# A change to a kernel

A Trainium2 kernel in raw Bass. Each change is traced through the code before it is run; then its result is given, and at the end why.

## The inputs

From the reference program:

~~~python
D_MODEL = 1024
BATCH = 1
SEQ = 256
DEPTH = 1
D_MIX = D_MODEL
N_HEADS_A = 8
HEAD_DIM_A = 64
DIL_CONFIGS = ((128, 1), (512, 4), (2048, 16))
Q_BLOCK = 128
N_HEADS_B = 8
QK_NOPE = 64
QK_ROPE = 32
V_DIM = 64
Q_LORA = 384
KV_LORA = 256
ROPE_BASE = 10000.0
D_FF = 2816
CONV_WIDTH = 3
EPS = 1e-6
NEG = -1e30
WIDTH_A = N_HEADS_A * HEAD_DIM_A
WIDTH_B = N_HEADS_B * V_DIM
IN_SIZES = (WIDTH_A, WIDTH_A, WIDTH_A, Q_LORA, KV_LORA, QK_ROPE)
D_IN = sum(IN_SIZES)
SPLIT_POINTS = tuple(int(v) for v in np.cumsum(IN_SIZES)[:-1])
DEPTH_2 = 4
N_MIXERS = 3
GRID_W = 64
CONV_WIDTH_2 = 31
NAT_HEADS = 16
NAT_HEAD_DIM = D_MODEL // NAT_HEADS
NAT_MAX_KH = 8
NAT_KW = 16
RET_HEADS = 4
RET_KEY_DIM = D_MODEL // RET_HEADS
RET_VAL_DIM = 2 * RET_KEY_DIM
RET_CHUNK = 128
RET_ROPE_BASE = 10000.0
FFN_DIM = ((8 * D_MODEL // 3 + 127) // 128) * 128
FFN_CONV_WIDTH = 3
N_CONV_LAYERS = (DEPTH_2 + 2) // 3
N_NAT_LAYERS = (DEPTH_2 + 1) // 3
N_RET_LAYERS = DEPTH_2 // 3
def setup_inputs(seed=0):
    out = dict(first_inputs(seed))
    for name, value in second_inputs(seed + 1).items():
        if name != "x":
            out[name + "_2"] = value
    return out
def setup_inputs(seed=0):
    import zlib
    import numpy as np
    out = dict(_drawn_inputs(seed))
    spreads = {}
    factors = {'norm1_g_2': 3.119,
     'norm2_g_2': 2.817,
     'conv_b_in_2': 4.588,
     'conv_ln_g_2': 4.291,
     'conv_ln_b_2': 4.737,
     'nat_q_norm_g_2': 8.0,
     'nat_k_norm_g_2': 8.0,
     'nat_rpb_2': 27.493,
     'ret_gn_g_2': 23.667,
     'ffn_dw_b_2': 2.773}
    for name, (base, spread) in spreads.items():
        noise = np.random.default_rng([zlib.crc32(name.encode()), seed]).standard_normal(out[name].shape)
        drawn = base * np.exp(spread * noise) if base else spread * noise
        out[name] = __import__('jax').numpy.asarray(drawn.astype(out[name].dtype))
    for name, factor in factors.items():
        out[name] = (out[name] * factor).astype(out[name].dtype)
    return out
~~~

## The kernel

This version passes the check below. Parts that the changes do not touch are left out, as marked.

~~~python
import math
import numpy as np
import concourse.bass as bass
from concourse import mybir
from collections import Counter
from contextlib import ExitStack
F32 = mybir.dt.float32
F32R = mybir.dt.float32r
ACT = mybir.ActivationFunctionType
ALU = mybir.AluOpType
AX = mybir.AxisListType
P = 128
S = 256
D = 1024
DT = D // P
CH = 2048
RING = 3
# ... lines 18 to 22 left out
HB, NOPE, ROPE = 8, 64, 32
SCALE_B = (NOPE + ROPE) ** -0.5
QL, KL = 384, 256
NH, NHD = 16, 64
GW, KW = 64, 16
VW = NHD + 1
# ... lines 29 to 99 left out
        for at, part in ((0, re), (REST, im), (32, swapped_im), (32 + REST, swapped_re)):
# ... lines 101 to 119 left out
def dilated_bias():
# ... lines 121 to 127 left out
    for h in range(HA):
        slope = 2.0 ** (-8.0 * (h + 1) / HA)
        out[:, h] = (-slope * dist + log_count).reshape(2, P, S).transpose(1, 0, 2)
    return out.reshape(P, -1)
def window_bias(rpb):
    col = np.arange(GW)
# ... lines 134 to 136 left out
    out = np.empty((2, GW, NH, 6, GW), np.float32)
    for r in range(2):
        out[r] = np.where(inside[None, None], rpb[:, 5 - r:11 - r][:, :, at], np.float32(NEG)).transpose(2, 0, 1, 3)
# ... lines 140 to 146 stand in the diff
    FIRST = CA["half_ones"]
    EARLY = PA["norm1_g_2"]
    HALF, QUARTER = CH // 2, CH // 4
    widths, loads, first_chunk = [], [], {}
    for name in stages:
# ... lines 152 to 154 left out
    widths.append(CH)
    loads.append(CH)
# ... lines 157 to 160 left out
    with ExitStack() as ctx:
        def sb(name, shape, dt=F32):
            return ctx.enter_context(nc.sbuf_tensor(name, shape, dt))
        def sem(name):
            return ctx.enter_context(nc.semaphore(name))
        raw = sb("raw", [P, RING, CH])
        w_hi = sb("w_hi", [P, RING, CH], F32R)
        w_lo = sb("w_lo", [P, RING, CH], F32R)
        x = sb("x", [P, 2, D])
        h_hi = sb("h_hi", [P, 16, S], F32R)
        h_lo = sb("h_lo", [P, 16, S], F32R)
        par = sb("par", [P, NP_])
        cst = sb("cst", [P, NC_])
        hn = sb("hn", [P, 2, S])
# ... lines 175 to 197 left out
        bank = [ctx.enter_context(nc.psum_tensor(f"bank{i}", [P, 512], F32)) for i in range(8)]
        stat = bank[7]
        DOWN0 = 3
        ORDER = (0, 2, 1, 3)
        raw_full = [sem(f"raw_full{i}") for i in range(RING)]
# ... lines 203 to 209 stand in the diff
        x_ready = sem("x_ready")
        gain_loaded = sem("gain_loaded")
        piece_sq, v_ready, turned = sem("piece_sq"), sem("v_ready"), sem("turned")
        root_diag, row_sum, row_done = sem("root_diag"), sem("row_sum"), sem("row_done")
# ... lines 214 to 218 left out
        hn_done, hhi_done, hlo_done = sem("hn_done"), sem("hhi_done"), sem("hlo_done")
# ... lines 220 to 250 left out
        def x_piece(q):
            return x[:, q // 2, (q % 2) * 512:(q % 2 + 1) * 512]
        def sum_at(q):
            return ss[:, 2 * (q % 2) + q // 2:2 * (q % 2) + q // 2 + 1]
        def turn_bank(n):
            return bank[DOWN0 + ORDER[n]]
# ... lines 257 to 287 left out
        def region(off, *dims):
            n = int(np.prod(dims))
            assert off + n <= ARENA, (off, n)
            v = arena[:, off:off + n]
            if len(dims) == 2:
                v = v.rearrange("p (a b) -> p a b", a=dims[0])
            return v
        sc_buf = region(0, 3, 512)
        pt_buf = region(1536, 2, 512)
        y_tok = region(2560, 2, D)
        A0 = 4608
        qk_a = region(A0, 8, S)
        v_a = region(A0 + 2048, 2, HA * VW)
        lat = region(A0 + 3088, 6, S)
        q_b = region(A0 + 4624, HB, S)
        k_b = region(A0 + 6672, HB, S)
# ... lines 304 to 309 stand in the diff
        lin = region(0, 2, 512)
        up_n = region(1536, 2, 512)
        u32 = region(1024, 2, S)
        xs = region(2560, 2, D)
        glu_in = region(0, 2, 512)
        glu_out = region(1024, 2, GROUP)
        wave = region(1536, 2, 512)
        y_conv = region(2560, 2, D)
        y_norm = region(0, 2, D)
# ... lines 319 to 345 left out
        block = ctx.enter_context(nc.Block())
        @block.sync
        def _(sp):
# ... lines 349 to 363 stand in the diff
            uneven = max([c + 1 for c in range(n_chunks) if loads[c] != CH] + [RING])
            start = -(-uneven // RING)
            end = n_chunks // RING
            for c in range(RING, start * RING):
                load(c)
            with sp.Fori(start, end) as i:
                for s in range(RING):
                    sp.wait_ge(lo_done, i * RING + (s - RING + 1))
                    sp.dma_start(raw[:, s, :], wstream[bass.ds(i * RING + s, 1)].rearrange("a p n -> (a p) n"))\
# ... lines 373 to 383 stand in the diff
            nc.gpsimd.memset(hn[:, 0, 0:P], 0.0).then_inc(idle_set, 1)
            def spread(rows, i):
                return bass.AP(tensor=rows.tensor, offset=rows[i:i + 1, 0:1].offset, ap=[[0, P], [1, D]])
            def conv_tables(j):
                nc.gpsimd.memset(wave_rest, 0.0).then_inc(rest_cleared, 1)
                k["cleared"] += 1
                pool.dma_start(tap_table, taps_in).then_inc(conv_loaded, 16)
                for b in range(3):
                    pool.dma_start(tap_rows[32 * b:32 * b + 32, :], conv_rows_in[j, 0:32, :]).then_inc(conv_loaded, 16)
                rows = bass.AP(tensor=conv_rows_in.tensor, offset=conv_rows_in[j, 32:33, 0:1].offset, ap=[[0, P], [1, 2 * D]])
                pool.dma_start(bias_row, rows).then_inc(conv_loaded, 16)
                pool.wait_ge(rest_cleared, k["cleared"])
                for at in (2 * REST, 32 + 2 * REST):
                    pool.dma_start(wave_rest[at:at + 1, :], conv_rows_in[j, 34:35, :]).then_inc(conv_loaded, 16)
# ... lines 398 to 400 left out
            def bias_table():
                ones_columns(v_n)
                for n in range(4):
                    part = slice(n * NH * 6 * GW // 4, (n + 1) * NH * 6 * GW // 4)
                    pool.dma_start(t_n[:, part], window_in[:, part]).then_inc(rpb_loaded, 16)
            def low_parts(c, piece, first_half=False):
                pool.wait_ge(hi_done, c + 1)
                pool.wait_ge(lo_done, c)
                for at in range(0, HALF if first_half else widths[c], piece):
                    part = slice(at, at + piece)
# ... lines 411 to 416 stand in the diff
                c0 = first_chunk[name]
                if name == "mix":
                    k["sq"] += 3
                    ones_columns(v_a)
                    ones_columns(v_b)
                    for h in range(HA):
                        if h == 2:
                            pool.wait_ge(hlo_done, DT + 5)
                        if h >= 4:
                            pool.wait_ge(biased, bias_count(h - 4))
                        pool.dma_start(bias_slot(h), bias_in[:, h * 512:(h + 1) * 512]).then_inc(bias_full[h % 4], 16)
                    for c in (17, 18, 19):
                        low_parts(c0 + c, 512)
                    pool.wait_ge(hlo_done, 2 * DT + 5)
                    pool.dma_start(post_gain, spread(gains_in, 0)).then_inc(gain_loaded, 16)
                if name == "ffn0":
                    pool.wait_ge(x_ready, 4)
                    pool.dma_start(post_gain, spread(gains_in, 1)).then_inc(gain_loaded, 16)
                if name.startswith("conv") and c0 == 0:
                    conv_tables(int(name[4:]))
                if name == "nat":
                    if c0 == 0:
                        bias_table()
                    for n in range(8):
# ... lines 441 to 443 left out
                        nc.gpsimd.tensor_tensor(lo, sq[:, g % 2, :], hi.bitcast(F32), ALU.subtract).then_inc(sq_lo_done, 1)
# ... lines 445 to 451 left out
                if name == "ret":
                    for c in range(8):
# ... lines 454 to 456 left out
                        nc.gpsimd.tensor_tensor(dst[:, 0, :], a[:, 0:S], b[:, S:2 * S], ALU.subtract).then_inc(rot_p, 1)
# ... lines 458 to 460 left out
                if after and after[0].startswith("conv"):
                    if k["x"]:
                        pool.wait_ge(x_ready, k["x"])
# ... lines 464 to 470 left out
        def _(act):
# ... lines 472 to 480 left out
            def half_hi_of(c, half):
                w = widths[c] // 2
                part = slice(half * w, half * w + w)
# ... lines 484 to 502 left out
            def split_h(tiles, silu=None):
                for i, t in enumerate(tiles):
                    act.wait_ge(hn_done, k["hn"] + 1)
# ... lines 506 to 510 left out
                    nc.scalar.activation(h_hi[:, t, :], h, ACT.Copy).then_inc(hhi_done, 1)
                    k["hn"] += 1
                    k["slot"] += 1
            def evac(c, dst, src, scale=1.0):
                act.wait_ge(chunk_used, c + 1)
                nc.scalar.activation(dst, src, ACT.Copy, scale=scale).then_inc(evac_done, 1)
# ... lines 517 to 538 left out
            def token_root():
                k["v"] += 1
                act.wait_ge(v_ready, k["v"])
                nc.scalar.activation(tok_y[:, :], tok_v[:, :], ACT.Abs_reciprocal_sqrt).then_inc(ars_done, 1)
            def x_squares(pieces):
                for n in pieces:
                    q = ORDER[n]
                    if k["x"]:
                        act.wait_ge(x_ready, k["x"] - 3 + n)
                    else:
                        act.wait_ge(x_loaded, 16)
                    nc.scalar.activation(xs_piece(q), x_piece(q), ACT.Square, accum_out=sum_at(q)).then_inc(piece_sq, 1)
# ... lines 551 to 577 stand in the diff
                token_root()
                split_hi(c0 + 2)
                if then:
                    then()
# ... lines 582 to 585 left out
                nc.scalar.activation(rs_row[:, :], stat[:, 0:S], ACT.Copy).then_inc(row_done, 1)
# ... lines 587 to 622 left out
            def turned_hi(group, gain):
# ... lines 624 to 626 left out
                for t in range(2):
                    part = src[:, t * S:(t + 1) * S]
# ... lines 629 to 891 left out
        def _(dve):
            k = Counter()
            slot_free = [0, 0]
            def split_lo(c, second=False):
                if c >= n_chunks or c in second_chunks and not second:
                    return
                w, s = widths[c], c % RING
                dve.wait_ge(hi_done, c + 1)
                if c - 1 in pool_lows:
                    dve.wait_ge(lo_done, c)
                nc.vector.tensor_tensor(w_lo[:, s, 0:w], raw[:, s, 0:w], w_hi[:, s, 0:w].bitcast(F32), ALU.subtract)\
                         .then_inc(lo_done, 1)
# ... lines 904 to 932 left out
            def normalize(sources, by_root=True):
                def lo(i):
                    slot, n_hhi, n_lo, t = pending[i]
                    dve.wait_ge(hhi_done, n_hhi)
                    nc.vector.tensor_tensor(h_lo[:, t, :], hn[:, slot, :], h_hi[:, t, :].bitcast(F32), ALU.subtract)\
                             .then_inc(hlo_done, 1)
                pending = []
                for i, (view, gain, t) in enumerate(sources):
                    slot = k["slot"] % 2
                    if slot_free[slot]:
                        dve.wait_ge(hlo_done, slot_free[slot])
# ... lines 944 to 956 left out
            def token_root(eps=None, between=None):
                v, y, t = tok_v[:, :], tok_y[:, :], tok_t[:, :]
                if k["newton"]:
                    dve.wait_ge(newton, k["newton"])
                dve.wait_ge(piece_sq, k["psq"] + 3)
                if eps is None:
                    nc.vector.tensor_scalar(v, ss[:, 0:2], 1.0 / D, EPS, ALU.mult, ALU.add).then_inc(newton, 1)
                else:
                    nc.vector.scalar_tensor_tensor(v, ss[:, 0:2], 1.0 / D, eps, ALU.mult, ALU.add).then_inc(newton, 1)
                k["psq"] += 4
                if between:
                    between()
                dve.wait_ge(piece_sq, k["psq"])
                dve.wait_ge(newton, k["newton"] + 1)
                nc.vector.scalar_tensor_tensor(v, ss[:, 2:4], 1.0 / D, v, ALU.mult, ALU.add).then_inc(v_ready, 1)
                k["newton"] += 1
                newton_steps()
            def newton_steps():
# ... lines 975 to 979 left out
                nc.vector.scalar_tensor_tensor(t, t, -0.5, v, ALU.mult, ALU.mult).then_inc(newton, 1)
                dve.wait_ge(newton, k["newton"] + 2)
                nc.vector.scalar_tensor_tensor(y, t, 1.5, y, ALU.add, ALU.mult).then_inc(newton, 1)
# ... lines 983 to 1008 stand in the diff
                for j in range(2):
                    d = hn[:, 0, j * P:(j + 1) * P]
                    if squared:
# ... lines 1012 to 1014 left out
                split_lo(c0 + 2)
# ... lines 1016 to 1024 left out
            def residual_sums(c):
                for n, q in enumerate(ORDER):
# ... lines 1027 to 1030 left out
                    nc.vector.tensor_tensor(x_piece(q), x_piece(q), bank[DOWN0 + q][:, :], ALU.add).then_inc(x_ready, 1)
                k["whole"] += 3
            def post(eps=None):
                k["gain"] += 16
                dve.wait_ge(gain_loaded, k["gain"])
# ... lines 1036 to 1042 left out
                def add(n):
                    q = ORDER[n]
                    dve.wait_ge(post_step, step0 + n + 1)
                    nc.vector.scalar_tensor_tensor(x_piece(q), xs_piece(q), tok_y[:, q // 2:q // 2 + 1], x_piece(q),
                                                   ALU.mult, ALU.add).then_inc(x_ready, 1)
# ... lines 1048 to 1132 left out
            def ffn(index, c0, gain):
# ... lines 1134 to 1159 left out
                def parts(t, a, d_used=None):
# ... lines 1161 to 1166 left out
                    nc.vector.tensor_copy(h_hi[:, slot, :], u32[:, a, :]).then_inc(uhi_done, 1)
# ... lines 1168 to 1170 left out
                def loop_split(i, a):
                    c = c0 + 1 + a
                    dve.wait_ge(hi_done, i * 3 + (c + 1))
                    nc.vector.tensor_tensor(w_lo[:, c % RING, :], raw[:, c % RING, :], w_hi[:, c % RING, :].bitcast(F32),
                                            ALU.subtract).then_inc(lo_done, 1)
# ... lines 1176 to 1199 left out
                parts(FT - 2, 0)
                gated_value(FT - 1, 1)
                parts(FT - 1, 1)
# ... lines 1203 to 1209 stand in the diff
                    return pcol(*pre_gain(name, t))
                if name == "mix":
                    cos, sin = cc("rope_cos", S), cc("rope_sin", S)
                    prenorm(gain, c0)
                    for c in range(9):
                        if c:
                            split_lo(c0 + c + 2)
# ... lines 1217 to 1242 left out
                    def turned_sums(i):
                        dve.wait_ge(rope_step, 5 + 2 * i)
                        for g in range(4):
                            part = slice(32 * g, 32 * g + 32)
                            nc.vector.tensor_tensor(q_b[64:96, 4 * i + g, :], rope_t[part, 0, i * S:(i + 1) * S],
                                                    rope_t[part, 1, i * S:(i + 1) * S], ALU.add).then_inc(rope_step, 1)
# ... lines 1249 to 1476 left out
                elif name == "ret":
# ... lines 1478 to 1562 left out
                    def head_parts(h):
                        for n in range(2):
                            k["hhi"] += 2
                            k["hlo"] += 2
                            dve.wait_ge(hhi_done, k["hhi"])
                            for t in range(2):
                                slot = 4 * h + 2 * n + t
                                nc.vector.scalar_tensor_tensor(h_lo[:, slot, :], o_bank(h, n)[:, t * S:(t + 1) * S],
                                                               pcol("ret_gn_g_2", slot), h_hi[:, slot, :].bitcast(F32),
                                                               ALU.mult, ALU.subtract).then_inc(hlo_done, 1)
# ... lines 1573 to 1595 left out
                    for c in range(29, 34):
                        split_lo(c0 + c)
# ... lines 1598 to 1600 left out
        @block.tensor
        def _(pe):
            k = Counter()
            ones, half_ones, ident = cc("ones", P), cc("half_ones", P), cc("ident", P)
# ... lines 1605 to 1614 stand in the diff
                            last = nc.tensor.transpose(turn_bank(n)[:, at:at + P], x[:, j, t * P:(t + 1) * P], ident)
                    last.then_inc(turned, 1)
            def keep_busy(n, unused):
                for _ in range(n):
                    nc.tensor.transpose(unused[:, 0:P], ident, ident)
            def root_row():
# ... lines 1621 to 1624 left out
                nc.tensor.matmul(stat[:, 0:S], ones, hn[:, 0, :], start=True, stop=True).then_inc(row_sum, 1)
            def product(dst, w_parts, x_parts, start, stop, **kw):
                nc.tensor.matmul(dst, w_parts[0], x_parts[0], start=start, stop=False, **kw)
                nc.tensor.matmul(dst, w_parts[1], x_parts[0], start=False, stop=False, **kw)
                return nc.tensor.matmul(dst, w_parts[0], x_parts[1], start=False, stop=stop, **kw)
            def weights(c, at, n=P):
                s = c % RING
                return w_hi[:, s, at:at + n], w_lo[:, s, at:at + n]
            def h_parts(t, a=0, n=S):
                return h_hi[:, t, a:a + n], h_lo[:, t, a:a + n]
            def feature_chunk(c, h0=0, n_k=8, n_m=2, wait_h=None, free=None, between=None):
                if free:
                    pe.wait_ge(*free)
# ... lines 1638 to 1655 stand in the diff
                pe.wait_ge(lo_done, c + 1)
                for j in range(2):
                    if not second and free and free[j]:
                        pe.wait_ge(*free[j])
                    dst = banks[j][:, :] if banks else bank[(c - second + j) % 3][:, :]
                    for t in range(n_k):
                        if wait_h is not None and j == 0:
                            pe.wait_ge(hlo_done, wait_h + n_k * second + t + 1)
                        a, b = h_parts(h0 + n_k * second + t, j * P, P)
# ... lines 1665 to 1667 left out
                        last = nc.tensor.matmul(dst, b, w[0], start=False, stop=bool(second) and t == n_k - 1, skip_group_check=True)
                    if second and j == 0:
                        last.then_inc(wide_half, 1)
                last.then_inc(chunk_used, 1)
            def sums(sources, matrix=None, width=S, start=True, stop=True):
# ... lines 1673 to 1676 left out
                for i, (views, ready, value) in enumerate(sources):
                    pe.wait_ge(ready, value)
                    for v, view in enumerate(views):
                        last = nc.tensor.matmul(stat[:, 0:width], matrix, view, start=start and i == 0 and v == 0,
                                                stop=stop and i == n - 1 and v == len(views) - 1)
                    last.then_inc(sum_done, 1)
# ... lines 1683 to 1694 left out
            def down_chunk(c, slot_c, h0, first=False, last_=False, wait_h=(), free=None, between=None, first_low=None):
                pe.wait_ge(*(first_low or (lo_done, c + 1)))
                for a, q in [(a, q) for a in range(2) for q in ORDER]:
                    if first_low and (a, q) == (1, ORDER[0]):
                        pe.wait_ge(lo_done, c + 1)
                    if q == ORDER[0] and wait_h:
# ... lines 1701 to 1710 left out
                    last = nc.tensor.matmul(dst, lo, w[0], start=False, stop=last_ and a == 1, skip_group_check=True)
# ... lines 1712 to 1730 left out
            def attention(scores, values, turned_groups):
                g0 = k["heads"]
                def score(g):
# ... lines 1734 to 1738 left out
                    for j in range(2):
                        last = nc.tensor.matmul(bank[g % 2][:, j * S:(j + 1) * S], *scores(g - g0, j), start=True, stop=True)
                    last.then_inc(score_done, 1)
                def transpose(g):
# ... lines 1743 to 1745 left out
                    for kt in range(2):
                        for j in range(2):
                            last = nc.tensor.transpose(bank[2 + g % 2][:, kt * S + j * P:kt * S + (j + 1) * P],
                                                       sc_buf[:, g % 3, j * S + kt * P:j * S + (kt + 1) * P], ident)
                    last.then_inc(pt_done, 1)
                def value(g):
# ... lines 1752 to 1755 left out
                    if h == 0 and g - g0 >= 8:
                        pe.wait_ge(hlo_done, k["hlo"] + (g - g0) // 2 - 2)
                    for j in range(2):
                        for kt in range(2):
                            last = nc.tensor.matmul(y_bank(group, j)[:, h * VW:(h + 1) * VW],
                                                    pt_buf[:, g % 2, kt * S + j * P:kt * S + (j + 1) * P], values(g - g0, kt),
                                                    start=kt == 0, stop=kt == 1)
                    last.then_inc(pv_done, 1)
# ... lines 1764 to 1774 left out
            def turn_outputs(group, dst, ready):
                pe.wait_ge(*ready)
                for t in range(2):
                    for j in range(2):
                        at = (2 * group + t) * P
                        last = nc.tensor.transpose(dst[:, t * S + j * P:t * S + (j + 1) * P], y_tok[:, j, at:at + P], ident)
                last.then_inc(y_turned, 1)
            def ffn(c0):
                T0 = k["ffn"] * FT
                def up(t, c, slot_c, between=None):
                    pe.wait_ge(lo_done, c + 1)
                    if not isinstance(t, int) or t >= 3:
                        pe.wait_ge(up_ready, t + (T0 - 1))
                    for m in range(2):
                        for kt in range(8):
                            last = product(bank[slot_c % 3][:, m * S:(m + 1) * S], weights(slot_c, (8 * m + kt) * P),
# ... lines 1791 to 1793 left out
                    last.then_inc(chunk_used, 1)
# ... lines 1795 to 1797 left out
                up(1, c0 + 1, c0 + 1, root_row)
# ... lines 1799 to 1803 left out
                        up(i * 2 + a, i * 3 + (c0 - 1 + a), c0 + 2 + a)
                    down(i - 1, i * 3 + (c0 + 1), c0 + 4)
                down(FT // 2 - 1, c0 + 32, c0 + 32, last_=True)
# ... lines 1807 to 1824 stand in the diff
                        free = (evac_v, v0 + c - 2) if c >= 3 else None
                        if c >= 7:
# ... lines 1827 to 1833 stand in the diff
                            sum_squares([512])
                    k["hlo"] += 8
                    def mix_scores(h, j):
                        if h < HA:
                            r = slice(64 * (h % 2), 64 * (h % 2) + 64)
# ... lines 1839 to 1873 left out
                elif name.startswith("conv"):
# ... lines 1875 to 1883 left out
                    def transform(e, c):
                        _, n = section(e)
# ... lines 1886 to 1888 left out
                        for t in range(2):
                            pe.wait_ge(part_lo, u0 + 2 * (1, 2, 3)[e] + t + 1)
                            x_parts = flat(h_hi[:, part_slots(e, t), :]), flat(h_lo[:, part_slots(e, t), :])
                            for b in range(3):
                                last = product(wave_bank(e, b)[:, 0:n], table(c, False, 3 * t + b), x_parts, t == 0, t == 1,
                                               skip_group_check=True)
                        last.then_inc(waved if e else chunk_used, 1)
                    def inverse(e, c):
                        _, n = section(e)
# ... lines 1898 to 1902 left out
                        for t in range(2):
# ... lines 1904 to 1906 left out
                            last = nc.tensor.matmul(y_bank_conv(e, t)[:, 0:n], table(c, True, 4 + t)[0][0:96, :],
# ... lines 1908 to 1983 left out
                elif name == "ret":
# ... lines 1985 to 2005 left out
                    def output(h):
                        pe.wait_ge(prob_done, 4 if h == 3 else h + 1)
                        for j in range(2):
                            for jt in range(2):
                                at = jt * S + j * P
                                last = nc.tensor.matmul(o_bank(h, j)[:, :], p_r[:, h % 2, at:at + P],
                                                        v_r[:, jt, h * RVD:(h + 1) * RVD], start=jt == 0, stop=jt == 1)
                            last.then_inc(ret_out, 1)
                    def turn_head(h):
                        pe.wait_ge(ret_gated, 2 * h + 2)
                        for n in range(2):
                            for t in range(2):
                                for j in range(2):
                                    at = (2 * n + t) * P
                                    last = nc.tensor.transpose(o_bank(h, n)[:, t * S + j * P:t * S + (j + 1) * P],
# ... lines 2021 to 2046 left out
def split_columns(w, cols):
    return w[:, cols].reshape(w.shape[0] // P, P, len(cols)).transpose(1, 0, 2)
def pack_weights(a, stages=ALL_STAGES):
# ... lines 2050 to 2052 left out
    def put(*blocks):
        nonlocal at
        flat = np.concatenate([b.reshape(P, -1) for b in blocks], 1)
        out[at, :, :flat.shape[1]] = flat
        at += 1
    def tiles(w, *cols):
        put(*[split_columns(w, c) for c in cols])
    def span(a0, n=P):
        return np.arange(a0, a0 + n)
# ... lines 2062 to 2064 left out
    def halves_of_rows(w, cols):
        flat = split_columns(w, cols)
        n_k = flat.shape[1] // 2
        put(flat[:, :n_k])
        put(flat[:, n_k:])
    def rows(w, n_chunks):
        for block_ in w.reshape(n_chunks, 2, P, D).transpose(0, 2, 1, 3):
            put(block_)
    for s in stages:
        if s == "mix":
            w = a["w_in"][0]
# ... lines 2076 to 2082 stand in the diff
            halves_of_rows(w, span(2 * 512, 512))
            for c in range(2):
                turned = [np.concatenate([(NOPE + ROPE) * h + NOPE + part for h in range(4 * c, 4 * c + 4)])
                          for part in (np.arange(ROPE), swap)]
                tiles(a["w_uq"][0], *turned)
            for w, width, n_chunks in ((a["w_uq"][0], NOPE + ROPE, 2), (a["w_ukv"][0], P, 2)):
                pairs = [np.concatenate([span(width * h, NOPE), span(width * (h + 1), NOPE)]) for h in range(0, HB, 2)]
                for c in range(n_chunks):
                    tiles(w, pairs[2 * c], pairs[2 * c + 1])
# ... lines 2092 to 2108 left out
        elif s.startswith("conv"):
            j = int(s[4:])
            w = a["conv_w_in_2"][j]
            fwd, inv, _ = dft_tables()
# ... lines 2113 to 2133 left out
def pack_params(a):
    at, n = param_layout()
    out = np.zeros((P, n), np.float32)
    def put(name, v):
        v = v.reshape(-1, P).T
        out[:, at[name]:at[name] + v.shape[1]] = v
# ... lines 2140 to 2143 left out
    for name in ("nat_q_norm_g_2", "nat_k_norm_g_2"):
        put(name, np.tile(a[name], (1, 2)))
# ... lines 2146 to 2152 left out
def conv_rows(a):
    out = np.zeros((2, 35, D), np.float32)
    out[:, :CW] = a["conv_dw_w_2"].reshape(2, CW, D)
    out[:, 32:34] = a["conv_b_in_2"].reshape(2, 2, D // GROUP, GROUP).transpose(0, 2, 1, 3).reshape(2, 2, D)
    out[:, 34] = a["conv_dw_b_2"]
    return out
def lay_out(inputs, stages=ALL_STAGES):
    a = {name: np.asarray(v) for name, v in inputs.items()}
# ... lines 2161 to 2166 stand in the diff
        "dilated_bias": dilated_bias(),
        "window_bias": window_bias(a["nat_rpb_2"][0]),
        "tap_table": dft_tables()[2],
        "conv_rows": conv_rows(a),
    }
def declare(nc, arrays, stages=ALL_STAGES):
    args = [nc.dram_tensor(name, v.shape, F32, kind="ExternalInput").ap() for name, v in arrays.items()]
    args.append(nc.dram_tensor("x_out", (2, P, D), F32, kind="ExternalOutput").ap())
    build_program(nc, *args, stages=stages)
# ... lines 2176 to 2183 left out
~~~

## The check

Each version is built for the chip and then run in the instruction-level simulator with its race detector on. The run must end, and the outputs must be finite and agree with the reference within bounds. A version can fail by a data race, a semaphore race, a deadlock, NaN or inf, wrong values, a read of memory that it has not written, or a refusal by the build. The simulator fills memory that was never written with NaN and refuses most reads of bytes that still belong to an earlier tile.

## Change 1, to the kernel above

~~~diff
--- before.py
+++ after.py
@@ -140,7 +140,7 @@
     return out.reshape(P, -1)
 def load_widths(name):
     return [CH] * len(chunk_widths(name)) if name.startswith("conv") else chunk_widths(name)
-def build_program(nc, wstream, x_in, params_in, gains_in, consts_in, bias_in, window_in, taps_in, conv_rows_in,
+def build_program(nc, wstream, x_in, turned_in, params_in, gains_in, consts_in, bias_in, window_in, taps_in, conv_rows_in,
                   out, stages=ALL_STAGES):
     PA, NP_ = param_layout()
     CA, NC_ = const_layout()
@@ -203,7 +203,9 @@
         bias_full = [sem(f"bias_full{i}") for i in range(4)]
         tables_loaded = sem("tables_loaded")
         quarter_full = [sem(f"quarter_full{i}") for i in range(2)]
+        first_half, turned_full = sem("first_half"), [sem(f"turned_full{i}") for i in range(2)]
         half_hi, half_lo = sem("half_hi"), sem("half_lo")
+        second_hi, second_lo = sem("second_hi"), sem("second_lo")
         idle_set = sem("idle_set")
         x_loaded, consts_loaded, rpb_loaded, stored = sem("x_loaded"), sem("consts_loaded"), sem("rpb_loaded"), sem("stored")
         hi_done, lo_done, chunk_used = sem("hi_done"), sem("lo_done"), sem("chunk_used")
@@ -304,6 +306,7 @@
         v_b = region(A0 + 8720, 2, HB * VW)
         rope_t = region(A0 + 9760, 2, 512)
         bias_a = region(A0 + 10784, 2, 512)
+        x_gains, x_turned = region(A0 + 4624, DT), region(A0 + 4624 + DT, DT, S)
         qk_n = region(A0, 16, S)
         v_n = region(A0 + 4096, 2, NH * VW)
         t_n = region(A0 + 6176, NH * 6 * GW)
@@ -349,15 +352,22 @@
             def load(c):
                 if c >= RING:
                     sp.wait_ge(lo_done, c - RING + 1)
+                if c == RING + 1:
+                    sp.wait_ge(second_lo, 2)
                 sp.dma_start(raw[:, c % RING, 0:loads[c]], wstream[c, :, 0:loads[c]]).then_inc(raw_full[c % RING], 16)
             x_rows = x_in.rearrange("j p d -> p j d")
+            split = DT + DT // 2 * S
+            first_rows = region(A0 + 4624, DT + DT * S)
+            sp.dma_start(first_rows[:, 0:split], turned_in[:, 0:split]).then_inc(turned_full[0], 16)
+            sp.dma_start(raw[:, 0, 0:QUARTER], wstream[0, :, 0:QUARTER]).then_inc(quarter_full[0], 16)
+            sp.dma_start(first_rows[:, split:], turned_in[:, split:]).then_inc(turned_full[1], 16)
+            sp.dma_start(raw[:, 0, QUARTER:HALF], wstream[0, :, QUARTER:HALF]).then_inc(quarter_full[1], 16)
+            sp.dma_start(raw[:, 0, HALF:CH], wstream[0, :, HALF:CH]).then_inc(raw_full[0], 16)
+            sp.dma_start(raw[:, 1, 0:HALF], wstream[1, :, 0:HALF]).then_inc(first_half, 16)
+            sp.dma_start(raw[:, 1, HALF:CH], wstream[1, :, HALF:CH]).then_inc(raw_full[1], 16)
             sp.dma_start(x[:, :, :], x_rows).then_inc(x_loaded, 16)
             sp.dma_start(cst[:, 0:FIRST], consts_in[:, 0:FIRST]).then_inc(consts_loaded, 16)
             sp.dma_start(par[:, 0:EARLY], params_in[:, 0:EARLY]).then_inc(consts_loaded, 16)
-            sp.dma_start(raw[:, 0, 0:QUARTER], wstream[0, :, 0:QUARTER]).then_inc(quarter_full[0], 16)
-            sp.dma_start(raw[:, 0, QUARTER:HALF], wstream[0, :, QUARTER:HALF]).then_inc(quarter_full[1], 16)
-            sp.dma_start(raw[:, 0, HALF:CH], wstream[0, :, HALF:CH]).then_inc(raw_full[0], 16)
-            load(1)
             load(2)
             sp.dma_start(par[:, EARLY:NP_], params_in[:, EARLY:NP_]).then_inc(tables_loaded, 16)
             sp.dma_start(cst[:, FIRST:NC_], consts_in[:, FIRST:NC_]).then_inc(tables_loaded, 16)
@@ -373,11 +383,12 @@
                       .then_inc(raw_full[s], 16)
             for c in range(end * RING, n_chunks):
                 load(c)
-            sp.wait_ge(x_ready, 4 * len(stages))
-            sp.dma_start(out.rearrange("j p d -> p j d"), x[:, :, :]).then_inc(stored, 16)
+            for n, q in enumerate(ORDER):
+                sp.wait_ge(x_ready, 4 * (len(stages) - 1) + n + 1)
+                sp.dma_start(out[q // 2, :, (q % 2) * 512:(q % 2 + 1) * 512], x_piece(q)).then_inc(stored, 16)
             for s in range(RING):
                 sp.wait_ge(raw_full[s], 16 * len(range(s, n_chunks, RING)))
-            sp.wait_ge(stored, 16)
+            sp.wait_ge(stored, 64)
         @block.gpsimd
         def _(pool):
             k = Counter()
@@ -411,6 +422,13 @@
                     last = nc.gpsimd.tensor_tensor(w_lo[:, c % RING, part], raw[:, c % RING, part],
                                                    w_hi[:, c % RING, part].bitcast(F32), ALU.subtract)
                 last.then_inc(first_lows if first_half else lo_done, 1)
+            pool.wait_ge(first_half, 16)
+            for n in range(2):
+                part = slice(n * QUARTER, (n + 1) * QUARTER)
+                nc.gpsimd.tensor_copy(w_hi[:, 1, part], raw[:, 1, part]).then_inc(second_hi, 1)
+                pool.wait_ge(second_hi, n + 1)
+                nc.gpsimd.tensor_tensor(w_lo[:, 1, part], raw[:, 1, part], w_hi[:, 1, part].bitcast(F32), ALU.subtract)\
+                         .then_inc(second_lo, 1)
             pool.wait_ge(consts_loaded, 32)
             pool.wait_ge(tables_loaded, 32)
             for name in stages:
@@ -551,27 +569,27 @@
             def prenorm(c0, gain, by_row=True, then=None):
                 if c0:
                     split_hi(c0 + 1, second=True)
-                if c0 == 0:
+                    x_squares((0, 1))
+                    for n in range(4):
+                        k["turned"] += 1
+                        act.wait_ge(turned, k["turned"])
+                        for t in (2 * n, 2 * n + 1):
+                            nc.scalar.activation(h_hi[:, t, :], turn_bank(n)[:, (t % 2) * S:(t % 2 + 1) * S], ACT.Identity,
+                                                 scale=gain(t)).then_inc(hhi_done, 1)
+                else:
                     act.wait_ge(idle_set, 1)
                     tables_of(ACT.Abs_reciprocal_sqrt)
-                    act.wait_ge(consts_loaded, 32)
-                else:
-                    x_squares((0, 1))
-                for n in range(4):
-                    k["turned"] += 1
-                    act.wait_ge(turned, k["turned"])
-                    for t in (2 * n, 2 * n + 1):
-                        nc.scalar.activation(h_hi[:, t, :], turn_bank(n)[:, (t % 2) * S:(t % 2 + 1) * S], ACT.Identity,
-                                             scale=gain(t)).then_inc(hhi_done, 1)
-                    if c0 == 0 and n < 2:
-                        quarter = slice(n * QUARTER, (n + 1) * QUARTER)
-                        act.wait_ge(quarter_full[n], 16)
-                        nc.scalar.activation(w_hi[:, 0, quarter], raw[:, 0, quarter], ACT.Copy).then_inc(half_hi, 1)
-                if c0 == 0:
-                    act.wait_ge(raw_full[0], 16)
-                    nc.scalar.activation(w_hi[:, 0, HALF:CH], raw[:, 0, HALF:CH], ACT.Copy).then_inc(hi_done, 1)
+                    for t in range(DT):
+                        if t % 4 == 0:
+                            act.wait_ge(turned_full[t // 4], 16)
+                        nc.scalar.activation(h_hi[:, t, :], x_turned[:, t, :], ACT.Identity, scale=x_gains[:, t:t + 1]).then_inc(hhi_done, 1)
+                        if t % 2 == 0:
+                            n = t // 2
+                            quarter = slice(n * QUARTER, (n + 1) * QUARTER)
+                            if n < 3:
+                                act.wait_ge(*((quarter_full[n], 16) if n < 2 else (raw_full[0], 16)))
+                            nc.scalar.activation(w_hi[:, 0, quarter], raw[:, 0, quarter], ACT.Copy).then_inc(half_hi if n < 3 else hi_done, 1)
                     act.wait_ge(raw_full[1], 16)
-                    nc.scalar.activation(w_hi[:, 1, 0:HALF], raw[:, 1, 0:HALF], ACT.Copy).then_inc(half_hi, 1)
                     nc.scalar.activation(w_hi[:, 1, HALF:CH], raw[:, 1, HALF:CH], ACT.Copy).then_inc(hi_done, 1)
                     x_squares((0, 1))
                 x_squares((2, 3))
@@ -983,26 +1001,33 @@
                 k["newton"] += 3
                 dve.wait_ge(newton, k["newton"])
             def prenorm(gain, c0, squared=False, by_row=True, then=None):
-                for n in range(4):
-                    k["hhi"] += 2
-                    dve.wait_ge(hhi_done, k["hhi"])
-                    for t in (2 * n, 2 * n + 1):
-                        nc.vector.scalar_tensor_tensor(h_lo[:, t, :], turn_bank(n)[:, (t % 2) * S:(t % 2 + 1) * S], gain(t),
+                if c0:
+                    for n in range(4):
+                        k["hhi"] += 2
+                        dve.wait_ge(hhi_done, k["hhi"])
+                        for t in (2 * n, 2 * n + 1):
+                            nc.vector.scalar_tensor_tensor(h_lo[:, t, :], turn_bank(n)[:, (t % 2) * S:(t % 2 + 1) * S], gain(t),
+                                                           h_hi[:, t, :].bitcast(F32), ALU.mult, ALU.subtract).then_inc(hlo_done, 1)
+                    split_lo(c0 + 1, second=True)
+                else:
+                    for t in range(DT):
+                        k["hhi"] += 1
+                        dve.wait_ge(hhi_done, k["hhi"])
+                        nc.vector.scalar_tensor_tensor(h_lo[:, t, :], x_turned[:, t, :], x_gains[:, t:t + 1],
                                                        h_hi[:, t, :].bitcast(F32), ALU.mult, ALU.subtract).then_inc(hlo_done, 1)
-                    if c0 == 0 and n != 2:
-                        part = (slice(0, QUARTER), slice(QUARTER, HALF), None, slice(HALF, CH))[n]
-                        dve.wait_ge(*((half_hi, n + 1) if n < 2 else (hi_done, 1)))
-                        nc.vector.tensor_tensor(w_lo[:, 0, part], raw[:, 0, part], w_hi[:, 0, part].bitcast(F32), ALU.subtract)\
-                                 .then_inc(half_lo if n < 2 else lo_done, 1)
+                        if t % 2 == 0:
+                            n = t // 2
+                            quarter = slice(n * QUARTER, (n + 1) * QUARTER)
+                            dve.wait_ge(*((half_hi, n + 1) if n < 3 else (hi_done, 1)))
+                            nc.vector.tensor_tensor(w_lo[:, 0, quarter], raw[:, 0, quarter], w_hi[:, 0, quarter].bitcast(F32), ALU.subtract)\
+                                     .then_inc(half_lo if n < 3 else lo_done, 1)
+                    dve.wait_ge(hi_done, 2)
+                    nc.vector.tensor_tensor(w_lo[:, 1, HALF:CH], raw[:, 1, HALF:CH], w_hi[:, 1, HALF:CH].bitcast(F32), ALU.subtract)\
+                             .then_inc(lo_done, 1)
                 k["hlo"] += 8
+                token_root()
                 if c0 == 0:
-                    for part, ready, made in ((slice(0, HALF), (half_hi, 3), half_lo), (slice(HALF, CH), (hi_done, 2), lo_done)):
-                        dve.wait_ge(*ready)
-                        nc.vector.tensor_tensor(w_lo[:, 1, part], raw[:, 1, part], w_hi[:, 1, part].bitcast(F32), ALU.subtract)\
-                                 .then_inc(made, 1)
-                else:
-                    split_lo(c0 + 1, second=True)
-                token_root()
+                    dve.wait_ge(consts_loaded, 32)
                 if not by_row:
                     split_lo(c0 + 2)
                     return
@@ -1203,7 +1228,6 @@
                 split_lo(c0 + 33)
                 split_lo(c0 + 34)
                 k["ffn"] += 1
-            dve.wait_ge(consts_loaded, 32)
             for name in stages:
                 c0 = first_chunk[name]
                 def gain(t, name=name):
@@ -1605,10 +1629,7 @@
             def turn():
                 for n in range(4):
                     if n % 2 == 0:
-                        if k["x"]:
-                            pe.wait_ge(x_ready, k["x"] - 2 + n)
-                        else:
-                            pe.wait_ge(x_loaded, 16)
+                        pe.wait_ge(x_ready, k["x"] - 2 + n)
                     for t in (2 * n, 2 * n + 1):
                         for j in range(2):
                             at = (t % 2) * S + j * P
@@ -1638,18 +1659,18 @@
                 if c > 1:
                     pe.wait_ge(lo_done, c + 1)
                 steps = [(m, t) for m in range(n_m) for t in range(n_k)]
-                if wait_h is not None and c:
+                if wait_h is not None:
                     steps = [(m, t) for t in range(n_k) for m in range(n_m)]
                 for m, t in steps:
-                    if c == 0 and (m, t) in ((0, 0), (0, 4), (1, 0)):
-                        pe.wait_ge(*((lo_done, 1) if m else (half_lo, t // 4 + 1)))
-                    if c == 1 and t == 0:
-                        pe.wait_ge(*((lo_done, 2) if m else (half_lo, 3)))
                     if wait_h is not None and m == 0:
                         pe.wait_ge(hlo_done, wait_h + t + 1)
-                    last = product(bank[c % 3][:, m * S:(m + 1) * S], weights(c, (m * n_k + t) * P), h_parts(h0 + t),
+                    if c == 0 and m == 0 and t % 2 == 0:
+                        pe.wait_ge(*((half_lo, t // 2 + 1) if t < 6 else (lo_done, 1)))
+                    if c == 1 and t % 4 == 0 and (m, t) != (1, 4):
+                        pe.wait_ge(*((lo_done, 2) if m else (second_lo, t // 4 + 1)))
+                    last = product(bank[c % 3][:, m * S:(m + 1) * S], weights(c, (m * n_k + t if c else 2 * t + m) * P), h_parts(h0 + t),
                                    (m, t) == (0, 0), t == n_k - 1, skip_group_check=True)
-                    if between and (m, t) == (1, 2):
+                    if between and (m, t) == ((0, 6) if c == 2 else (1, 2)):
                         between()
                 last.then_inc(chunk_used, 1)
             def token_chunk(c, second, h0=0, n_k=4, free=None, wait_h=None, banks=None):
@@ -1807,18 +1828,16 @@
                 k["hlo"] += 8
                 k["ffn"] += 1
             pe.wait_ge(idle_set, 1)
-            for _ in range(9):
+            for _ in range(18):
                 nc.tensor.matmul(bank[7][:, 0:P], hn[:, 0, 0:P], hn[:, 0, 0:P], start=True, stop=True)
-            pe.wait_ge(consts_loaded, 32)
             for name in stages:
                 c0 = first_chunk[name]
                 if name == "ffn0":
                     pe.wait_ge(tables_loaded, 32)
                 if k["x"] and name in ("ffn0", "conv0"):
                     keep_busy(24, bank[7])
-                turn()
-                if not k["x"]:
-                    keep_busy(20, bank[7])
+                if k["x"]:
+                    turn()
                 e0, v0 = k["evac"], k["ev"]
                 if name == "mix":
                     for c in range(9):
@@ -1827,7 +1846,7 @@
                             token_chunk(c0 + c, c == 8, free=[free, (evac_v, v0 + c - 1)])
                         else:
                             feature_chunk(c0 + c, wait_h=k["hlo"] if c == 0 else None, free=free,
-                                          between=root_row if c == 1 else None)
+                                          between=root_row if c == 2 else None)
                         if c == 2:
                             sum_squares([512, S])
                         elif c == 3:
@@ -2076,7 +2095,7 @@
             q0, kv0, r0 = 3 * 512, 3 * 512 + QL, 3 * 512 + QL + KL
             swap = np.concatenate([np.arange(16, 32), np.arange(16)])
             key = np.concatenate([np.arange(32), np.arange(32), np.arange(32), swap]) + r0
-            tiles(w, span(q0), span(q0 + P))
+            put(np.stack([split_columns(w, span(q0)), split_columns(w, span(q0 + P))], 2))
             tiles(w, span(q0 + 2 * P), span(kv0))
             tiles(w, span(kv0 + P), key)
             columns(w, 4)
@@ -2161,6 +2180,7 @@
     return {
         "wstream": pack_weights(a, stages),
         "x_in": np.ascontiguousarray(a["x"][0].reshape(2, P, D)),
+        "turned_in": np.concatenate([a["norm_mix_pre"].reshape(DT, P).T, split_columns(a["x"][0].T, np.arange(S)).reshape(P, DT * S)], 1),
         "params": pack_params(a),
         "gains": np.concatenate([a["norm_mix_post"], a["norm_ffn_post"]]),
         "consts": build_constants(),
~~~

### Trace

1. The hunks in order.
 - `build_program` gains the argument `turned_in`.
 - New semaphores: `first_half`, `turned_full[2]`, `second_hi`, `second_lo`.
 - New arena views `x_gains` and `x_turned` at A0+4624.
 - SP: new first loads, a `second_lo` wait at chunk 4, and the output stored in four pieces.
 - Pool: hi and lo parts of the first half of chunk 1.
 - ACT `prenorm`: at c0 == 0 it reads `x_turned` instead of the turned banks; its `turned` and `consts_loaded` waits go.
 - DVE `prenorm`: the same change, and the `consts_loaded` wait moves behind `token_root`.
 - PE `turn`: the `x_loaded` branch goes.
 - PE `feature_chunk`: new order and weight offsets for chunk 0, new waits for chunks 0 and 1, and `between` at (0, 6) for chunk 2.
 - PE start: 18 warm-up matmuls, no `consts_loaded` wait, no first `turn()`, no `keep_busy(20)`; `root_row` moves to chunk 2.
 - Packing: chunk 0 is interleaved, and `turned_in` is built on the host.

2. Shapes of `turned_in`. The gains are [128, 8] and `split_columns(x.T, arange(256))` gives (128, 8, 256), so 2056 columns in all. `split = 8 + 4*256 = 1032`. The first DMA covers the gains and t = 0..3, the second t = 4..7. ACT waits `turned_full[0]` at t = 0 and `turned_full[1]` at t = 4. DVE reads after `hhi_done`, which follows those waits. The dictionary order `x_in`, `turned_in`, `params` matches the signature.

3. Does the view collide with live arena data? It covers A0+4624 to A0+6680: all of `q_b` and the first 8 columns of `k_b`. `v_b` at A0+8720 and `v_a` ending at A0+3088 are clear, so `ones_columns` is harmless. Writers of `q_b` and `k_b` take projected values from PE chunks, and PE passes `hlo_done` 8 in chunk 0, after every ACT and DVE read of `x_turned`. The body of `bias_slot` is left out; `bias_a` at A0+10784 is clear.

4. Chunk 0 packing. `np.stack(..., 2)` gives (128, 8, 2, 128), so tile (t, m) is at (2t+m)*128, as `weights(c, (... 2 * t + m) * P)` reads. Quarter n (512 columns) holds t = 2n and 2n+1. ACT makes quarters 0, 1, 2 with `half_hi` 1, 2, 3 and quarter 3 with `hi_done` 1; the waits are `quarter_full[0]`, `quarter_full[1]`, then `raw_full[0]` for both remaining quarters. DVE follows with `half_lo` 1, 2, 3 and `lo_done` 1. PE waits `half_lo` 1 at t=0, 2 at t=2, 3 at t=4 and `lo_done` 1 at t=6, always at m=0, which comes first in t-major order. This closes.

5. Does the interleaved order break accumulation in bank 0? The start flag is set only at (0, 0). The Trainium skill's page on PSUM says that such a matmul clears the bits of the whole bank in the quadrants it writes, so (1, 0) without start finds clear bits and overwrites. Later steps add. This closes.

6. Chunk 1. Pool waits `first_half` 16, copies 0:512, waits `second_hi` 1, subtracts and raises `second_lo` 1; then the same for 512:1024 with value 2. ACT and DVE make 1024:2048 with `hi_done` 2 and `lo_done` 2. PE waits `second_lo` 1 at (0,0), 2 at (0,4), and `lo_done` 2 at (1,0); offsets (8m+t)*128 agree.

7. Slot reuse of chunk 1. Raw slot 1 is reloaded by `load(4)`, which waits `lo_done` 2 and `second_lo` 2. Is load(4) explicit? The `w_uq` turned tiles take 3*128*2 = 768 columns, a narrow chunk beyond index 4, so `start * RING` exceeds 4 and the load is in the Python loop. Both raw halves are covered, and `raw_full[1]` is still raised once for chunk 1.

8. `root_row` at chunk 2, step (0, 6). Is there a cycle? PE needs `lo_done` 3 to enter chunk 2. DVE issues `split_lo(c0 + 2)` after the diagonals, and ACT issues `split_hi(c0 + 2)` before it makes `rs_row`. Chunk 2 has `free` None, since `c >= 3` is needed for a wait. Chunk 2 packs two 8-tile groups, so (0, 6) exists. No printed line closes a cycle.

9. The constants. PE no longer waits `consts_loaded`. Its first user is `root_row`, which depends on the DVE diagonals; DVE passes `consts_loaded` 32 before writing them. ACT uses `x_gains` in place of `par` in the first prenorm, and afterwards row results carry the order. DVE's `token_root` takes only immediates and `ss`. This closes, apart from the left-out wait lines of `root_row`.

10. The output. The last stage raises `x_ready` in ORDER, four times. The waits 4*(len-1)+1..4 match pieces 0, 2, 1, 3, and [128, 512] slices match on both sides. Four stores make 64. This closes.

11. Waits lost with the first `turn()`. Pool sets `hn[:, 0, 0:P]` and raises `idle_set`. PE waits `idle_set` and issues 18 × `nc.tensor.matmul(bank[7][:, 0:P], hn[:, 0, 0:P], hn[:, 0, 0:P], ...)`, none with an increment. DVE later writes `d = hn[:, 0, j * P:(j + 1) * P]`; for j = 0 these are the same bytes. Which wait orders that write behind the PE reads?
 Before the change: warm-ups, then transposes with `last.then_inc(turned, 1)`, ACT waits `turned`, ACT raises `hhi_done`, and DVE waits `hhi_done`. Matmuls complete in program order, as the Trainium skill's page on TensorE says, so the chain covered the reads.

12. The chain after the change, over DVE's waits up to the diagonal:
 - `hhi_done` 1..8: ACT behind `idle_set` and `turned_full`, Pool and DMA only.
 - `half_hi` 1..3 and `hi_done` 1, 2: ACT behind `quarter_full` and `raw_full`, DMA only.
 - `piece_sq` 3 and 4: ACT behind `x_loaded`.
 - `newton`: DVE itself; the root between `v_ready` and `ars_done` is ACT behind DVE.
 - `consts_loaded` 32: DMA.
 None of these comes from PE. PE's first increment is `chunk_used` at the end of chunk 0, and no printed DVE wait before the diagonal reads it. The write-after-write against Pool's memset is covered through ACT's `idle_set` wait, but the warm-up reads are not.

13. Could the gap be filled elsewhere? ACT's `split_hi(c0 + 2)` comes after its `token_root()` and fills slot 2 for the first time; DVE's use of it follows the diagonals. Lines 1012 to 1014 are left out; they follow `if squared:` and stand where the diagonal is written. A PE-derived wait there is not shown. In time the warm-ups would probably finish well before the diagonal, but nothing printed makes that an order.

14. Weighing. Data layout, split handshakes, slot reuse, accumulation and output all close. The open fault is the write-after-read on `hn[:, 0, 0:P]` between PE warm-ups and the first DVE diagonal, left by the removal of the `turned` handshake. Values would likely remain right, so the race detector is what would report it, on the first prenorm. The forecast is a data race; the remaining doubt is the three left-out lines and how the detector treats accesses far apart in time.

Verdict before the run: it fails with a data race (chance of passing: 24 in 100).

### Result

The version failed with a data race.

~~~text
RaceCondition: Single-core race (core 0)
WRITE(hn) without proper synchronization with prior op READ(hn) which is PE instruction #18, but this WRITE is only synchronized with PE instructions through #0.
Prior Instruction I-5026 :  PE Matmult out=[dt.float32@bank7_set:[[512, 128], [1, 128]]] in=[dt.float32@hn_set:[[512, 128], [1, 128]], dt.float32@hn_set:[[512, 128], [1, 128]]] start_tensor_calc=True stop_tensor_calc=True tile_size=(128, 128) tile_position=(0, 0) 
Current Instruction I-2206 : DVE TensorScalarPtr wait:S[consts_loaded]>=32 out=[dt.float32@hn_set:[[512, 128], [1, 128]]] in=[dt.float32@cst_set:[[2432, 128], [1, 128]], dt.float32@tok_y_set:[[2, 128], [1, 1]]] op0=AluOpType.mult reverse0=False op1=AluOpType.bypass reverse1=False apply_transpose=False is_tensor_scalar_addr=False is_scalar_tensor_tensor=False is_tensor_tensor_scan=False negate_second_output=False  update:S[root_diag]++1
~~~

## Trying a fix

Steps 11 and 12 already found this fault. PE instruction #18, I-5026, is the last of the 18 warm-up matmuls reading `hn[:, 0, 0:P]`. I-2206 is the DVE diagonal write behind `consts_loaded` 32, synchronized with PE only through #0.

~~~diff
--- before.py
+++ after.py
@@ -207,5 +207,5 @@
         half_hi, half_lo = sem("half_hi"), sem("half_lo")
         second_hi, second_lo = sem("second_hi"), sem("second_lo")
-        idle_set = sem("idle_set")
+        idle_set, warmups_done = sem("idle_set"), sem("warmups_done")
         x_loaded, consts_loaded, rpb_loaded, stored = sem("x_loaded"), sem("consts_loaded"), sem("rpb_loaded"), sem("stored")
         hi_done, lo_done, chunk_used = sem("hi_done"), sem("lo_done"), sem("chunk_used")
@@ -1029,4 +1029,5 @@
                 if c0 == 0:
                     dve.wait_ge(consts_loaded, 32)
+                    dve.wait_ge(warmups_done, 1)
                 if not by_row:
                     split_lo(c0 + 2)
@@ -1830,5 +1831,6 @@
             pe.wait_ge(idle_set, 1)
             for _ in range(18):
-                nc.tensor.matmul(bank[7][:, 0:P], hn[:, 0, 0:P], hn[:, 0, 0:P], start=True, stop=True)
+                last = nc.tensor.matmul(bank[7][:, 0:P], hn[:, 0, 0:P], hn[:, 0, 0:P], start=True, stop=True)
+            last.then_inc(warmups_done, 1)
             for name in stages:
                 c0 = first_chunk[name]
~~~

The last warm-up raises `warmups_done` on completion, and DVE waits for it before its first write to `hn`, so all 18 reads come first. The warm-ups wait only for `idle_set` from Pool, so no cycle arises, and no existing count shifts. The remaining risk is a second race that the first report hid, for instance at a left-out wait around `root_row` or at a reader of the constants. Chance of passing: 85 in 100.

The patched version passed the check.

The run confirms that one counted increment behind the warm-ups and one DVE wait close the race in the simulator; the patched version was not run on a chip. The patch cures the fault and keeps every part of the change. It gives up only the freedom of DVE to write the diagonal while warm-ups run. A DVE wait for `chunk_used` 1 at the same place would also order the write, but behind all of chunk 0.

## Why change 1 failed

The rule is that a write must be ordered after an earlier read of the same bytes on another engine. Before the change, the warm-ups preceded the first `turn()` on PE, and its `last.then_inc(turned, 1)` led through ACT's `turned` wait and `hhi_done` to DVE. The Trainium skill's TensorE page says that matmuls complete in program order, so one later increment covered all the warm-ups.

On a chip the results would likely be unharmed (not run): an overtaken warm-up only changes discarded values in `bank[7]`, and `root_row` later overwrites its columns with `start=True` from the same engine.

The trace in hindsight. The forecast was right. Steps 11 and 12 decided it: they matched the warm-up reads to the diagonal write at j = 0 and listed DVE's waits, none fed by PE. Step 13 left lines 1012 to 1014 open; the message settles this, since it finds the write synchronized with PE only through #0. The `consts_loaded` wait that it shows on that write confirms step 9's order of the constants before the diagonal. Step 9 also left the wait lines of `root_row` open, and the pass of the patched version closes that doubt for the simulator. Step 8 found no cycle in the printed lines, and that pass agrees. Step 13's timing estimate was a guess that the result does not measure. The trace named no second fault, and the patched version showed none.

To carry over. When a change removes an increment or a wait, list the earlier reads and writes, such as those of uncounted warm-up matmuls, whose completion was carried only by that handshake. Then check each later conflicting access to those bytes from another engine or a DMA for a wait that still covers them.
